# A change to a kernel

A Trainium2 kernel in raw Bass. Each change is traced through the code before it is run; then its result is given, and at the end why.

## The inputs

From the reference program:

~~~python
D_MODEL = 1024
BATCH = 1
SEQ = 512
DEPTH = 2
DEC_BATCH = 8
DEC_SEQ = 16
PAST_LEN = 512
CHUNK = 64
N_MIXERS = 2
N_ATTN_LAYERS = (DEPTH + 1) // 2
N_SSM_LAYERS = DEPTH // 2
N_HEADS = 16
HEAD_DIM = D_MODEL // N_HEADS
N_KV_HEADS = 4
GQ = N_HEADS // N_KV_HEADS
IDX_HEADS = 8
IDX_DIM = 64
TOPK_MAX = 256
QBLOCK = 128
IDX_SCALE = (IDX_HEADS * IDX_DIM) ** -0.5
ATTN_SCALE = HEAD_DIM ** -0.5
ATTN_IN_COLS = N_HEADS * HEAD_DIM + 2 * N_KV_HEADS * HEAD_DIM + IDX_HEADS * IDX_DIM + IDX_DIM + IDX_HEADS
NUM_BUCKETS = 32
MAX_DISTANCE = 128
EXPAND = 2
D_INNER = EXPAND * D_MODEL
SSM_HEAD_DIM = 64
SSM_HEADS = D_INNER // SSM_HEAD_DIM
SSM_GROUPS = 8
HEADS_PER_GROUP = SSM_HEADS // SSM_GROUPS
D_STATE = 128
D_CONV = 4
CONV_DIM = D_INNER + 2 * SSM_GROUPS * D_STATE
SSM_IN_COLS = D_INNER + CONV_DIM + SSM_HEADS
D_FF = 4 * D_MODEL
EPS = 1e-6
kernel_name = 'dsa_mamba2_streaming_hybrid_step'
~~~

The reference program's inputs, by name, type and shape:

~~~text
x_prompt: float32 [1, 512, 1024]
x_sample: float32 [8, 16, 1024]
cache_k: float32 [1, 8, 512, 4, 64]
cache_v: float32 [1, 8, 512, 4, 64]
cache_idx_k: float32 [1, 8, 512, 64]
state_conv: float32 [1, 8, 3, 4096]
state_ssm: float32 [1, 8, 32, 64, 128]
rel_bias: float32 [32, 16]
norm_mix: float32 [2, 1024]
norm_ffn: float32 [2, 1024]
norm_final: float32 [1024]
attn_w_in: float32 [1, 1024, 2120]
attn_w_o: float32 [1, 1024, 1024]
ssm_w_in: float32 [1, 1024, 6176]
ssm_conv_w: float32 [1, 4, 4096]
ssm_conv_b: float32 [1, 4096]
ssm_dt_bias: float32 [1, 32]
ssm_a_log: float32 [1, 32]
ssm_d: float32 [1, 32]
ssm_norm: float32 [1, 2048]
ssm_w_out: float32 [1, 2048, 1024]
mlp_w_up: float32 [2, 1024, 4096]
mlp_w_down: float32 [2, 4096, 1024]
~~~

## The kernel

This version passes the check below. Parts that the changes do not touch are left out, as marked.

~~~python
import math
import numpy as np
import concourse.bass as bass
from concourse import mybir
F32 = mybir.dt.float32
F32R = mybir.dt.float32r
BF16 = mybir.dt.bfloat16
ACT = mybir.ActivationFunctionType
ALU = mybir.AluOpType
AX = mybir.AxisListType
P = 128
D = 1024
KC = D // P
SEQ = 512
DB, DS, PAST = 8, 16, 512
T = SEQ + DB * DS
# ... lines 17 to 19 left out
IH, ID = 8, 64
KEYS_S = PAST + DS
# ... lines 22 to 31 left out
SH, SG, HPG, DSTATE, DCONV = 32, 8, 4, 128, 4
# ... lines 33 to 37 left out
LOWEST = -3.0e38
REL0 = -(PAST + DS - 1)
NREL = 656
B_QI, B_KI, B_K, B_V, B_Q = 0, 4, 5, 7, 9
B_O = 17
B_MLP0 = B_O + 8
B_DT = B_MLP0 + 64
B_SSM = B_DT + 1
# ... lines 46 to 48 left out
def shape_constants():
# ... lines 50 to 61 left out
    sel = np.zeros((P, DS), np.float32)
# ... lines 63 to 71 left out
def build(nc, A, O, S):
    base = [16512]
    top = nc.sbuf_usable_end
    def at(name, shape, dt, offset):
        size = int(np.prod(shape[1:])) * (2 if dt == BF16 else 4)
        assert offset + size <= top, (name, offset + size, top)
        return nc.alloc_sbuf_tensor_at(name, list(shape), dt, offset=offset)
# ... lines 79 to 83 left out
    def sem(name):
        if name not in sems:
            sems[name] = nc.alloc_semaphore(name)
        return sems[name]
    xT = sb("xT", [P, KC, T])
    b1_at = base[0]
    b1H = sb("b1H", [P, KC, T], F32R); b1L = sb("b1L", [P, KC, T], F32R)
# ... lines 91 to 99 left out
    ident, tri, bdtri = cst[:, 0:128], cst[:, 128:256], cst[:, 256:384]
    after, bdafter, blk = cst[:, 384:512], cst[:, 512:640], cst[:, 640:648]
    sel = sb("sel", [P, DS])
# ... lines 103 to 110 left out
    psum = nc.alloc_psum_tensor("psum", [P, 8, 512], F32)
    def bank(i, n=512, k=1):
        return psum[:, i, 0:n] if k == 1 else psum[:, i:i + k, :].rearrange("p a b -> p (a b)")[:, 0:n]
# ... lines 114 to 122 left out
    mm_done = sem("mm_done")
    out_free = sem("out_free")
# ... lines 125 to 129 left out
    class Block:
        def __init__(self, c, v=0):
            self.c, self.v = c, v
            self.slot, self.n, self.use = c % 2, c + 2 * v, c // 2 + v
            self.first = isinstance(v, int) and c + 2 * v < 2
    def settled(eng):
        eng.sem_inc(passed, 1)
    def load_slab(sp, b, src):
        if not b.first:
            sp.wait_ge(w_lo, b.n - 1)
            if not isinstance(b.v, int):
                settled(sp)
        for s, d in src:
            sp.dma_start(d(W[:, b.slot]), s).then_inc(w_landed[b.slot], 16)
# ... lines 144 to 147 left out
    def split_hi(act, b, by_four=0):
        act.wait_ge(w_landed[b.slot], 32 * (b.use + 1 + by_four))
        if not b.first:
            act.wait_ge(mm_done, b.n - 1)
        act.activation(WH[:, b.slot], W[:, b.slot], ACT.Copy).then_inc(w_hi, 1)
    def split_lo(dve, b):
        dve.wait_ge(w_hi, b.n + 1)
        dve.tensor_tensor(WL[:, b.slot], W[:, b.slot], WH[:, b.slot].bitcast(F32),
                          ALU.subtract).then_inc(w_lo, 1)
    def multiply(pe, b, RH, RL, m=P, ready=None, between=None):
        pe.wait_ge(w_lo, b.n + 1)
        if not b.first:
            pe.wait_ge(out_free, b.n - 1)
# ... lines 161 to 167 stand in the diff
                    last = pe.matmul(psum[0:m, 2 * b.slot + h, 0:TH], w[:, b.slot, k, 0:m],
                                     r[:, k, h * TH:(h + 1) * TH],
                                     start=(k == 0 and i == 0), stop=(k == KC - 1 and i == 2))
        last.then_inc(mm_done, 1)
    def chunk_act(act, nu, d, g, H, ready):
        n = 8 * nu + d
        act.wait_ge(*ready)
        if H is not None:
            act.activation(H[:, d], xT[:, d], ACT.Copy, scale=vcol[:, g + d:g + d + 1]).then_inc(gx_hi, 1)
# ... lines 177 to 219 left out
    def norm_act_copy(act, nu):
        act.wait_ge(rs_step, 4 * nu + 4)
        act.activation(RS[:, 0:512], bank(5), ACT.Copy).then_inc(rs_ready, 1)
        act.activation(RS[:, 512:T], bank(6, P), ACT.Copy).then_inc(rs_ready, 1)
# ... lines 224 to 230 left out
    qiT = at("qiT", [P, 4, T], F32, b2_at + 20480)
    kT = at("kT", [P, 2, T], F32, b2_at + 30720)
    vT = at("vT", [P, 2, T], F32, b2_at + 35840)
    s1 = [S0]
    def sa(name, shape, dt=F32):
        t = at(name, shape, dt, s1[0])
        s1[0] += (int(np.prod(shape[1:])) * (2 if dt == BF16 else 4) + 31) // 32 * 32
        return t
    OFF = [0, 128, 384, 768]
    NPK = 1280
    biasP = sa("biasP", [P, NH, 256])
    biasS = sa("biasS", [P, 2, KEYS_S])
    cfar = sa("cfar", [P, NH])
    maskP = sa("maskP", [P, NPK], BF16)
# ... lines 245 to 250 stand in the diff
    wiT = sa("wiT", [P, T])
    wtok = sa("wtok", [P, 4, IH])
    wcol = sa("wcol", [P, DB])
# ... lines 254 to 276 stand in the diff
    osm = at("osm", [P, 2, P], F32, sq_at + 4224 + 1280 + 1024)
    def slab_g1(b):
        w = A["attn_w_in"][0]
        if b < B_KI:
            return slab(w, 0, O_QI + P * b)
        if b == B_KI:
            return slab(w, 0, O_KI, ID + IH)
        if b < B_Q:
            return slab(w, 0, O_K + P * (b - B_K))
        c = b - B_Q
        h = 8 * (c // 4) + c % 4
        wv = w.rearrange("(k p) c -> p k c", p=P)
        return [(wv[:, :, h * HD:(h + 1) * HD], lambda t: t[:, :, 0:HD]),
                (wv[:, :, (h + 4) * HD:(h + 5) * HD], lambda t: t[:, :, HD:P])]
    def slab_o(c0):
        wv = A["attn_w_o"][0].rearrange("(a g j d) c -> a g d j c", a=2, g=2, j=4)
        return [(wv[a, g, :, :, bass.ds(c0, P)], lambda t, a=a, g=g: t[64 * g:64 * g + 64, 4 * a:4 * a + 4])
                for a in range(2) for g in range(2)]
# ... lines 295 to 302 left out
    wi_out = sem("wi_stored"); wi_col = sem("wi_columns_landed")
    wt_turn = sem("wi_turned"); wt_rdy = sem("wi_ready")
    iq = sem("index_products"); ir = sem("index_relu"); isum = sem("index_sums")
    ki_in = [sem("cached_ki_landed0"), sem("cached_ki_landed1")]
    it = sem("cached_ki_turned"); ik = sem("cached_ki_copied"); ip = sem("index_new_copied")
    iqs = sem("sample_index_products"); iR = sem("sample_index_weighted")
# ... lines 309 to 315 stand in the diff
    ex = sem("exp_done"); tp = sem("probs_turned"); pte = sem("probs_copied"); pv = sem("pv_done")
    oe = sem("heads_normalized"); rv = sem("sums_inverted"); ot = sem("heads_turned")
    oth = sem("heads_hi"); otl = sem("heads_lo")
    kp_in = [sem("cached_kv_landed0"), sem("cached_kv_landed1")]
    ptn = sem("probs_copied_past"); qz = sem("sample_q_zeroed")
# ... lines 321 to 326 stand in the diff
        dve.wait_ge(mm_done, b.n + 1)
        xd = xT[:, d] if isinstance(d, int) else xT[:, bass.ds(d, 1)].rearrange("p o t -> p (o t)")
        dve.tensor_tensor(halves(xd), out_all(b.slot), halves(xd), ALU.add).then_inc(out_free, 1)
    def at_chunk(t, m):
        return t[:, m] if isinstance(m, int) else t[:, bass.ds(m, 1)].rearrange("p o t -> p (o t)")
    def mlp_quarters(eng, quarter):
        quarter(0)
        with eng.Fori(1, 3) as q:
            quarter(q)
        quarter(3)
    def mlp_sp(sp, B, layer, stop=None):
# ... lines 338 to 345 left out
    def mlp_pe(pe, B, layer, nu):
        def quarter(q):
            n0 = 32 * layer + 8 * q
            first = isinstance(q, int) and q == 0
# ... lines 350 to 362 left out
    def mlp_act(act, B, layer, nu, g, last):
        def up(b, n, m, first=False):
# ... lines 365 to 370 left out
        def quarter(q):
            n0 = 32 * layer + 8 * q
# ... lines 373 to 394 left out
    def mlp_dve(dve, B, layer, nu, g, last):
        def up(b, n, m, first=False):
# ... lines 397 to 406 left out
        def quarter(q):
            n0 = 32 * layer + 8 * q
# ... lines 409 to 588 left out
    def ssm_pe_steps(pe, g, u):
        E, L = (g is not None), (u is not None)
        mid = [[] for _ in range(6)]; end = [[] for _ in range(6)]
# ... lines 592 to 613 left out
    def ssm_group_pe(pe, g, u, extra=None):
        mid, end = ssm_pe_steps(pe, g, u)
# ... lines 616 to 683 left out
    def mask_cb(dve, g):
        dve.wait_ge(tCB, g + 1)
        wait(dve, wps, g)
        dve.tensor_tensor(cbm[:, 0:SEQ].rearrange("p (t l) -> p t l", l=P), bank(6).rearrange("p (t l) -> p t l", l=P),
                          tri.unsqueeze(1).broadcast_to([P, 4, P]), ALU.mult).then_inc(cbs, 1)
        dve.tensor_tensor(cbm[:, SEQ:T], psum[:, 7, 0:P], bdtri, ALU.mult).then_inc(cbs, 1)
    def x_tok(dve, g, p):
# ... lines 691 to 694 left out
        for dst, f in ((xdt, dt_t), (xddt, ddt)):
            v = f[:, :, bass.ds(4 * g + 2 * p, 2)]
# ... lines 697 to 707 stand in the diff
        wait(dve, gnw, 5 * u)
        dve.tensor_copy(gs5[:, 3], psum[:, 7, 256:256 + NT]).then_inc(gsc, 1)
# ... lines 710 to 734 left out
    def y_scaled(dve, u):
        dve.wait_ge(tSPR, u + 1)
        for p in range(2):
            dve.scalar_tensor_tensor(Yg[:, p], Yg[:, p], vcol[:, bass.ds(40 + 2 * u + p, 1)], bank(6, T, 2),
                                     ALU.mult, ALU.mult).then_inc(yo, 1)
    def ssm_group_dve(dve, g, u):
        L = u is not None
# ... lines 742 to 759 left out
        if L:
# ... lines 761 to 764 left out
        z_evac(dve, g, 0)
        if L:
            copy_sums(dve, u)
        x_tok(dve, g, 0)
# ... lines 769 to 777 stand in the diff
        n = [0]
        def step(ins, wait_last=True):
# ... lines 780 to 803 left out
    def silu_rows(act, g, j):
# ... lines 805 to 814 left out
        act.activation(dst[:, 0:SEQ], conv_out[:, s, 0:SEQ], ACT.Silu, bias=bias).then_inc(silu, 1)
# ... lines 816 to 818 left out
    def copy_prev(act, u, p):
        act.wait_ge(tPV, 2 * u + p + 1)
        wait(act, tY, 2 * u)
        act.activation(prevT[:, p].rearrange("p b n -> p (b n)"), bank(6, 1024, 2), ACT.Copy).then_inc(pvc, 1)
    def copy_states(act, u):
        act.wait_ge(tSF, u + 1)
        wait(act, sp_st, 16 * u)
        act.activation(stf[:].rearrange("p q n -> p (q n)"), psum[:, 5, 0:256], ACT.Copy).then_inc(sfc, 1)
# ... lines 827 to 830 left out
    def decays(act, g):
# ... lines 832 to 836 left out
        for h in range(2):
            r = slice(64 * h, 64 * h + 64)
            act.activation(EXp[r], v[r, :, h], ACT.Exp).then_inc(exq, 1)
        act.activation(dec[:], bc[:, :, 0:SEQ].rearrange("p h (t l) -> p h t l", l=P)[:, :, :, P - 1], ACT.Exp).then_inc(exq, 1)
# ... lines 841 to 850 stand in the diff
        last.then_inc(ep, 1)
    def exp_w(act, u):
        act.wait_ge(ep, u + 1)
        act.activation(Wm[:], Wm[:], ACT.Exp, scale=-1.0).then_inc(ee, 1)
    def ssm_group_act(act, g, u):
        L = u is not None
        b0 = lambda j: Block(B_SSM + j + 2, 3 * g)
        if L:
            copy_prev(act, u, 0)
        split_hi(act, b0(0), 4)
# ... lines 861 to 868 left out
        if g_is_first(g):
            act.wait_ge(acm, 1)
            act.activation(acs_row[:], bank(5, T, 2)[0:SH], ACT.Copy).then_inc(acs, 1)
            act.activation(acs_t[:].rearrange("p t h -> p (t h)"), psum[:, 4, 0:160], ACT.Copy).then_inc(acs, 1)
# ... lines 873 to 879 left out
        split_hi(act, b0(3), 4)
# ... lines 881 to 884 left out
        act.activation(Btok[:], bank(4, T, 2), ACT.Copy).then_inc(bt_, 1)
        if L:
            square_y(act, u, 1)
        split_hi(act, b0(4), 4)
        act.wait_ge(out_free, (Block(B_SSM + 4, 3 * g)).n + 1)
        act.activation(sz[:, 0], sz[:, 0], ACT.Silu).then_inc(zs, 1)
# ... lines 891 to 898 stand in the diff
    def pad_rows(pool, g, j):
        m, s, c = 4 * g + j, j % 2, conv_chunk(g, j)
        wait(pool, cvs, 4 * m - 4)
        settled(pool)
        pool.tensor_copy(raw[:, s, 3 + SEQ:NR].rearrange("p (b i) -> p b i", b=DB)[:, :, 0:3],
                         conv_old[:, :, bass.ds(c, 1)].rearrange("p (b r) o -> p b (r o)", r=3)).then_inc(pads, 1)
    def keep_rows(pool, g, j):
        m, s, c = 4 * g + j, j % 2, conv_chunk(g, j)
        pool.wait_ge(out_free, Block(B_SSM + j, 3 * g).n + 1)
        settled(pool)
        pool.tensor_copy(conv_new[:, 0:24, bass.ds(c, 1)].rearrange("p (b r) o -> p b (r o)", r=3),
                         raw[:, s, 3 + SEQ:NR].rearrange("p (b i) -> p b i", b=DB)[:, :, DS:])
        pool.tensor_copy(conv_new[:, 24:27, bass.ds(c, 1)].rearrange("p r o -> p (r o)"),
                         raw[:, s, SEQ:SEQ + 3]).then_inc(tails, 1)
    def skip_rows(pool, g, p):
# ... lines 914 to 916 left out
        pool.tensor_tensor(Ysum[:, p], xs[:, p], dcol[:, bass.ds(2 * g + p, 1)].broadcast_to([P, T]), ALU.mult).then_inc(yds, 1)
# ... lines 918 to 926 left out
    def ssm_group_pool(pool, g, u):
        L = u is not None
# ... lines 929 to 980 left out
    def ssm_group_sp(sp, g, u):
        L, last = u is not None, isinstance(g, int) and g == SG - 1
# ... lines 983 to 1028 left out
    def y_split_dve(dve, k):
        H, L = (b2H, b2L) if k < 8 else (b1H, b1L)
# ... lines 1031 to 1113 left out
    def tail_pe(pe):
# ... lines 1115 to 1123 left out
        multiply(pe, Block(B_DT), b2H, b2L, ready=(gx_lo, 16))
# ... lines 1125 to 1130 left out
        mid, end = ssm_pe_steps(pe, None, SG - 1)
        for d in range(KC):
            multiply(pe, Block(B_OUT + d), b2H, b2L, ready=(y_lo, 0) if d == 0 else None,
                     between=(lambda d=d: run(mid[d])) if d < 6 and mid[d] else None)
# ... lines 1135 to 1259 left out
    with nc.Block() as block:
        @block.sync
        def _(sp):
# ... lines 1263 to 1266 left out
            sp.dma_start(x_stage[:, 0:4], A["x_prompt"][0].rearrange("(t p) d -> p t d", p=P)).then_inc(x_in, 16)
            sp.dma_start(x_stage[:, 4], A["x_sample"].rearrange("b i d -> (b i) d")).then_inc(x_in, 16)
# ... lines 1269 to 1272 left out
            sp.dma_start(v_stage[:, 1], A["ssm_conv_w"][0].rearrange("t (r c) -> (t r) c", c=P)).then_inc(c_in, 16)
            sp.dma_start(v_stage[0:32, 2], A["ssm_conv_b"].rearrange("l (r c) -> (l r) c", c=P)).then_inc(c_in, 16)
            sp.dma_start(oh_stage[:], A["c_onehot"]).then_inc(c_in, 16)
            sp.dma_start(rb_stage[:], A["rel_bias"]).then_inc(c_in, 16)
            load_slab(sp, Block(0), slab_g1(0))
            load_slab(sp, Block(1), slab_g1(1))
            sp.dma_start(rep_stage[:], A["c_rep"].rearrange("p (b r) -> p b r", b=DB)).then_inc(rep_in, 16)
            sp.wait_ge(tb_sb, 1)
            sp.dma_start(S["bias"], tb_stage[:].unsqueeze(1).broadcast_to([NH, DS, NREL])).then_inc(tb_out, 16)
# ... lines 1282 to 1288 left out
            for gj in range(8):
                sp.dma_start(biasS[DS * gj:DS * gj + DS],
                             skew(bt, gj * DS * NREL + DS - 1,
                                  [[NREL - 1, DS], [8 * DS * NREL, 2], [1, KEYS_S]])).then_inc(bias_in, 16)
            sp.dma_start(cfar[:], skew(A["rel_bias"], (NB_ // 2 - 1) * NH, [[0, P], [1, NH]])).then_inc(bias_in, 16)
            for b in range(2, 7):
                load_slab(sp, Block(b), slab_g1(b))
            sp.wait_ge(out_free, 5)
            sp.wait_ge(ki_ev, 1)
            sp.dma_start(kiT[64:128], kiT[0:64]).then_inc(ki_dup, 16)
            sp.dma_start(S["wi"], wiT[64:72, SEQ:T]).then_inc(wi_out, 16)
            sp.wait_ge(wi_out, 16)
            for par in range(2):
                for j in range(4):
# ... lines 1303 to 1332 stand in the diff
                sp.dma_start(O[name + "_prompt"].rearrange("l b (t p) h d -> p (l b t) (h d)", p=P),
                             kvtok[:, 0:4, lo:lo + 256]).then_inc(store, 16)
# ... lines 1335 to 1340 left out
            sp.wait_ge(mk, 28)
            def load_kv(i, s):
# ... lines 1343 to 1347 left out
                sp.dma_start(VN[:, s], S["vs"][bass.ds(2 * DS * i + DS * s, DS), :]).then_inc(kp_in[s], 16)
# ... lines 1349 to 1356 left out
        def _(pool):
# ... lines 1358 to 1360 left out
            pool.tensor_copy(identb[:], ident).then_inc(ident_rdy, 1)
# ... lines 1362 to 1365 left out
            pool.wait_ge(out_free, 5)
# ... lines 1367 to 1375 left out
            with pool.Fori(0, DB) as b:
# ... lines 1377 to 1388 left out
                pool.tensor_copy(repst[:], rep[:, bass.ds(b, 1), :].rearrange("p o r -> p (o r)")).then_inc(skq, 1)
            tail_pool(pool)
        @block.tensor
        def _(pe):
            pe.sem_inc(iqs, 1)
            pe.sem_inc(isl, 1)
            pe.wait_ge(c_in, 160)
            for n, (rows, col) in enumerate(((56, 0), (P, 64), (32, 192))):
                pe.transpose(psum[:, 4, col:col + rows], v_stage[0:rows, n], ident[0:rows, 0:rows]).then_inc(v_turn, 1)
# ... lines 1398 to 1413 left out
            multiply(pe, Block(1), b1H, b1L)
            pe.wait_ge(tb_sb, 1)
            norm_pe_spread(pe, 0)
            for b in range(2, 7):
                multiply(pe, Block(b), b1H, b1L, ID + IH if b == B_KI else P)
            pe.wait_ge(out_free, 5)
            for t in range(4):
                last = pe.transpose(psum[:, 7, 8 * t:8 * t + 8], wiT[64:72, t * P:(t + 1) * P], ident[64:72, 64:72])
# ... lines 1422 to 1462 stand in the diff
                if t >= 2:
                    pe.wait_ge(kve, t - 1)
                for n in range(4):
                    src = (kT, vT)[n // 2]
                    last = pe.transpose(psum[:, 4 + t % 2, n * P:(n + 1) * P], src[:, n % 2, t * P:(t + 1) * P], ident)
                last.then_inc(kvt, 1)
            for t in range(NT):
                last = pe.transpose(psum[:, 6, t * ID:(t + 1) * ID], kiT[0:64, t * P:(t + 1) * P], ident[0:64, 0:64])
            last.then_inc(kvt, 1)
# ... lines 1472 to 1477 stand in the diff
                          start=True, stop=False)
                pe.matmul(psum[:, u % 4, 0:n], identb[:], maskP[:, OFF[t]:OFF[t] + n],
                          start=False, stop=True).then_inc(qk, 1)
            def turn(u):
                a, t, j, gp = UNITS[u]
# ... lines 1483 to 1485 left out
                for q in range(t + 1):
                    last = pe.transpose(psum[:, 4 + u % 2, q * P:(q + 1) * P], PR[:, u % 4, q * P:(q + 1) * P], ident)
                last.then_inc(tp, 1)
            def weigh(u):
                a, t, j, gp = UNITS[u]
# ... lines 1491 to 1493 left out
                g = 2 * a + gp
                for q in range(t + 1):
                    last = pe.matmul(psum[:, 6, (2 * j + gp) * HD:(2 * j + gp + 1) * HD],
# ... lines 1497 to 1499 left out
            def turn_heads(w):
                pe.wait_ge(oe, w + 1)
                if w:
                    pe.wait_ge(otl, w)
# ... lines 1504 to 1511 stand in the diff
                logits(u)
            for u in range(NU):
# ... lines 1514 to 1541 left out
            def turn_probs(b, a):
# ... lines 1543 to 1550 left out
                pe.transpose(psum[0:DS, 7, 256:384], PRS[:, a, PAST:KEYS_S], ident).then_inc(tp, 1)
# ... lines 1552 to 1573 left out
                    sample_logits(b + 1)
                turn_sample_heads(b)
# ... lines 1576 to 1581 stand in the diff
            sample_stream(0, 0, 0)
            sample_stream(1, 1, 0)
            with pe.Fori(1, DB // 2 - 1) as i:
# ... lines 1585 to 1588 left out
            pe.wait_ge(otl, NU // 8 + DB)
            tail_pe(pe)
# ... lines 1591 to 1596 stand in the diff
            act.wait_ge(ident_rdy, 2)
            for d in range(KC):
                chunk_act(act, 0, d, 0, b1H, (x_ready, d + 1))
            norm_act_sqrt(act, 0)
# ... lines 1601 to 1628 stand in the diff
                act.activation(kvtok[:, t], bank(4 + t % 2), ACT.Copy).then_inc(kve, 1)
            def exp(u):
# ... lines 1631 to 1634 left out
                act.activation(PR[:, u % 4, 0:n], PR[:, u % 4, 0:n], ACT.Exp, bias=nmx[:, u // 8 % 2, u % 8:u % 8 + 1],
                               accum_out=sums[:, u // 8 % 2, u % 8:u % 8 + 1]).then_inc(ex, 1)
            def copy_turned(u):
# ... lines 1638 to 1641 left out
                act.activation(PT[:, u % 2, 0:n], bank(4 + u % 2, n), ACT.Copy).then_inc(pte, 1)
            def heads_hi(w):
                a, t = w // 4, w % 4
                act.wait_ge(ot, w + 1)
                act.activation(b1H[:, 4 * a:4 * a + 4, t * P:(t + 1) * P],
                               bank(7).rearrange("p (j q) -> p j q", j=4), ACT.Copy).then_inc(oth, 1)
# ... lines 1648 to 1655 left out
            def sample_keys(b):
                act.wait_ge(skt, 2 * b + 1)
                act.wait_ge(qk, NU + 2 * b)
                act.activation(kpT[:, 0, 0:PAST], bank(6), ACT.Copy).then_inc(ske, 1)
            def sample_exp(b):
                for a in range(2):
                    act.wait_ge(neg, NU + 2 * b + a + 1)
                    act.activation(PRS[:, a], PRS[:, a], ACT.Exp, bias=nmx[:, 0, a:a + 1],
                                   accum_out=sums[:, 0, a:a + 1]).then_inc(ex, 1)
# ... lines 1665 to 1680 left out
        def _(dve):
            dve.sem_inc(iR, 1)
            split_lo(dve, Block(0))
            split_lo(dve, Block(1))
            for n, (dst, n0, w) in enumerate(((vcol[:], 0, 56), (cw[:].rearrange("p t r -> p (t r)"), 64, P), (cb_[:], 192, 32))):
                dve.wait_ge(v_turn, 3)
                dve.tensor_copy(dst, psum[:, 4, n0:n0 + w]).then_inc(v_rdy, 1)
# ... lines 1688 to 1697 left out
            def scaled(b, dst, scale=None, rows=slice(0, P)):
                if scale is None:
                    return dve.tensor_tensor(halves(dst), out_all(b.slot, rows), halves(RS[rows]), ALU.mult)
                return dve.scalar_tensor_tensor(halves(dst), out_all(b.slot, rows), scale, halves(RS[rows]),
                                                ALU.mult, ALU.mult)
            for n in range(7):
                b = Block(n)
                dve.wait_ge(mm_done, n + 1)
                if n < B_KI:
                    scaled(b, qiT[:, n]).then_inc(out_free, 1)
                elif n == B_KI:
                    scaled(b, kiT[0:64], None, slice(0, 64)).then_inc(ki_ev, 1)
                    scaled(b, wiT[64:72], IDX_SCALE, slice(64, 72)).then_inc(out_free, 1)
                else:
                    scaled(b, kT[:, n - B_K]).then_inc(out_free, 1)
                split_lo(dve, Block(n + 2))
# ... lines 1714 to 1720 stand in the diff
                if h == 0:
                    dve.tensor_scalar(SC[:, o:o + m], relu_[:, n % 2, 0:m], wtok[:, t, 0:1], None, ALU.mult).then_inc(isum, 1)
                else:
# ... lines 1724 to 1770 stand in the diff
                dst = maskP[:, OFF[q + 1]:OFF[q + 1] + m] if q < 3 else maskS[:]
                if q:
                    dve.wait_ge(mk, 7 * q)
                dve.tensor_scalar(gt[:, 0:m], sc, thr, 0.0, ALU.is_gt, ALU.add, accum_out=c).then_inc(mk, 1)
                dve.wait_ge(mk, 7 * q + 1)
                dve.tensor_scalar(need, c, -1.0, float(KTOP[q]), ALU.mult, ALU.add).then_inc(mk, 1)
                dve.tensor_scalar(eq[:, 0:m], sc, thr, None, ALU.is_equal).then_inc(mk, 1)
                dve.wait_ge(mk, 7 * q + 3)
                dve.tensor_tensor_scan(ceq[:, 0:m], ones[:].broadcast_to([P, m]), eq[:, 0:m], 0.0,
                                       ALU.mult, ALU.add).then_inc(mk, 1)
                dve.wait_ge(mk, 7 * q + 4)
                dve.scalar_tensor_tensor(eq[:, 0:m], ceq[:, 0:m], need, eq[:, 0:m], ALU.is_le, ALU.mult).then_inc(mk, 1)
                dve.wait_ge(mk, 7 * q + 5)
                dve.tensor_tensor(gt[:, 0:m], gt[:, 0:m], eq[:, 0:m], ALU.add).then_inc(mk, 1)
                dve.wait_ge(mk, 7 * q + 6)
                dve.tensor_scalar(dst, gt[:, 0:m], -1.0, -NEG, ALU.add, ALU.mult).then_inc(mk, 1)
            dve.memset(maskP[:, 0:P], 0.0).then_inc(mk0, 1)
            dve.wait_ge(mk0, 4)
            dve.memset(maskP[0:64, 64:128], NEG).then_inc(mk0, 1)
# ... lines 1790 to 1792 left out
                    dve.wait_ge(kve, t)
                dve.tensor_copy(kvtok[:, t], bank(4 + t % 2)).then_inc(kve, 1)
# ... lines 1795 to 1800 stand in the diff
                mx, nm = nmx[:, u // 8 % 2, u % 8:u % 8 + 1], None
                dve.wait_ge(qk, u + 1)
                if u >= 4:
                    dve.wait_ge(tp, u - 3)
                init = LOWEST
                if far > 0:
                    dve.tensor_tensor_reduce(PR[:, u % 4, 0:far], psum[:, u % 4, 0:far],
                                             cfar[:, h:h + 1].broadcast_to([P, far]), 1.0, LOWEST, ALU.add, ALU.max,
                                             accum_out=mxf[:, u % 2:u % 2 + 1]).then_inc(mf, 1)
                    dve.wait_ge(mf, sum(v[1] >= 2 for v in UNITS[:u + 1]))
                    init = mxf[:, u % 2:u % 2 + 1]
                near = max(far, 0)
                n = P * (t + 1) - near
                dve.tensor_tensor_reduce(PR[:, u % 4, near:near + n], psum[:, u % 4, near:near + n],
                                         biasP[:, h, 256 - n:256], 1.0, init, ALU.add, ALU.max,
                                         accum_out=mxv[:, u % 2:u % 2 + 1]).then_inc(ttr, 1)
                dve.wait_ge(ttr, u + 1)
                dve.tensor_scalar(mx, mxv[:, u % 2:u % 2 + 1], -1.0, None, ALU.mult).then_inc(neg, 1)
            mf = sem("far_max")
            def copy_turned(u):
                n = P * (UNITS[u][1] + 1)
                dve.wait_ge(tp, u + 1)
                if u:
                    dve.wait_ge(pte, u)
                if u >= 2:
                    dve.wait_ge(pv, u - 1)
                dve.tensor_copy(PT[:, u % 2, 0:n], bank(4 + u % 2, n)).then_inc(pte, 1)
            def normalize(w):
                dve.wait_ge(ex, 8 * w + 8)
                dve.reciprocal(rinv[:], sums[:, w % 2]).then_inc(rv, 1)
# ... lines 1831 to 1834 left out
                dve.tensor_tensor(Osb[:].rearrange("p j g d -> p (j g) d"), bank(6).rearrange("p (h d) -> p h d", d=HD),
                                  rinv[:].unsqueeze(2).broadcast_to([P, 8, HD]), ALU.mult).then_inc(oe, 1)
            def heads_lo(w):
                a, t = w // 4, w % 4
                dve.wait_ge(oth, w + 1)
                sl = (slice(0, P), slice(4 * a, 4 * a + 4), slice(t * P, (t + 1) * P))
# ... lines 1841 to 1849 stand in the diff
                    copy_turned(u)
                if u % 8 == 0 and u:
# ... lines 1852 to 1856 left out
            def sample_keys(b):
                dve.wait_ge(skt, 2 * b + 2)
                dve.wait_ge(qk, NU + 2 * b)
                dve.tensor_copy(kpT[:, 1, 0:PAST], bank(6)).then_inc(ske, 1)
            def sample_max(b):
                for a in range(2):
# ... lines 1863 to 1865 left out
                    dve.tensor_tensor_reduce(PRS[:, a], bank(2 * a, KEYS_S, 2), biasS[:, a], 1.0, LOWEST,
                                             ALU.add, ALU.max, accum_out=mxv[:, a:a + 1]).then_inc(ttr, 1)
                    dve.wait_ge(ttr, NU + 2 * b + a + 1)
                    dve.tensor_scalar(nmx[:, 0, a:a + 1], mxv[:, a:a + 1], -1.0, None, ALU.mult).then_inc(neg, 1)
# ... lines 1870 to 1874 left out
            def sample_normalize(b):
                dve.wait_ge(ex, NU + 2 * b + 2)
                dve.reciprocal(rinv[:, 0:2], sums[:, 0, 0:2]).then_inc(rv, 1)
# ... lines 1878 to 1880 left out
                dve.tensor_tensor(osm[:], psum[:, 7, 0:256].rearrange("p (a d) -> p a d", a=2),
                                  rinv[:, 0:2].unsqueeze(2).broadcast_to([P, 2, P]), ALU.mult).then_inc(oe, 1)
# ... lines 1883 to 1915 left out
_SCRATCH = [("y", (DI, T)), ("acs", (SH, T)), ("bias", (NH, DS, NREL)), ("wi", (IH, P)), ("scores", (P, KEYS_S)), ("vs", (P, 256))]
def kernel(**inputs):
# ... lines 1918 to 1923 left out
    A = {n: nc.dram_tensor(n, a.shape, F32, kind="ExternalInput").ap() for n, a in arrays.items()}
    O = {n: nc.dram_tensor(n, s, F32, kind="ExternalOutput").ap() for n, s in _OUTS}
    S = {n: nc.dram_tensor("scratch_" + n, s, F32, kind="Internal").ap() for n, s in _SCRATCH}
# ... lines 1927 to 1929 left out
~~~

## The check

Each version is built for the chip and then run in the instruction-level simulator with its race detector on. The run must end, and the outputs must be finite and agree with the reference within bounds. A version can fail by a data race, a semaphore race, a deadlock, NaN or inf, wrong values, a read of memory that it has not written, or a refusal by the build. The simulator fills memory that was never written with NaN and refuses most reads of bytes that still belong to an earlier tile.

## Change 1, to the kernel above

~~~diff
--- before.py
+++ after.py
@@ -161,7 +161,9 @@
         for k in range(KC):
             if ready:
                 pe.wait_ge(ready[0], ready[1] + k + 1)
-            if between and k == 4:
+            if isinstance(between, list):
+                between[k]()
+            elif between and k == 4:
                 between()
             for i, (w, r) in enumerate(((WH, RH), (WH, RL), (WL, RH))):
                 for h in range(2):
@@ -245,6 +247,13 @@
     maskS = sa("maskS", [P, KEYS_S], BF16)
     kiT = sa("kiT", [P, T])
     g2 = s1[0]
+    SC = sa("SC", [P, NPK - 128 + KEYS_S])
+    gt = sa("gt", [P, KEYS_S]); eq = sa("eq", [P, KEYS_S]); ceq = sa("ceq", [P, KEYS_S])
+    m8 = sa("m8", [P, 4, 8])
+    cnt = sa("cnt", [P, 4, 2])
+    WKs = sa("WKs", [P, KEYS_S])
+    VP = at("VP", [P, 2, 4, 256], F32, g2)
+    g3 = s1[0]
     KI = sa("KI", [P, 2, 4, 2, ID])
     kiP = sa("kiP", [P, KEYS_S])
     qist = sa("qist", [P, 4, DS])
@@ -254,23 +263,19 @@
     relu_ = sa("relu_", [P, 2, SEQ])
     Rs = sa("Rs", [P, KEYS_S])
     selo = sa("selo", [DS, 2, KEYS_S])
-    SC = sa("SC", [P, NPK - 128 + KEYS_S])
-    WK = sa("WK", [P, NPK - 128 + KEYS_S])
-    m8 = sa("m8", [P, 4, 8])
-    cnt = sa("cnt", [P, 4, 2])
-    gt = sa("gt", [P, KEYS_S]); eq = sa("eq", [P, KEYS_S]); ceq = sa("ceq", [P, KEYS_S])
+    WK = sa("WK", [P, NPK - 128])
     SPAN = [(0, 256), (256, 384), (640, 512), (1152, KEYS_S)]
     KTOP = [TOP_P, TOP_P, TOP_P, TOP_S]
-    s1[0] = g2
+    s1[0] = g3
     PR = sa("PR", [P, 4, SEQ])
     PT = sa("PT", [P, 2, 640])
     Osb = sa("Osb", [P, GQ, 2, HD])
     kvtok = sa("kvtok", [P, NT, 512])
-    VP = sa("VP", [P, 2, 4, 256])
     KP = at("KP", [P, 2, 4, 256], F32, b2_at + 20480)
     VN = at("VN", [DS, 2, 256], F32, b2_at + 35840)
-    nmx = sa("nmx", [P, 2, 8]); mxv = sa("mxv", [P, 2]); mxf = sa("mxf", [P, 2]); sums = sa("sums", [P, 2, 8]); rinv = sa("rinv", [P, 8])
-    PRS = at("PRS", [P, 2, KEYS_S], F32, g2)
+    nmx = sa("nmx", [P, 2, 8]); mxv = sa("mxv", [P, 2]); mxf = sa("mxf", [P, 2])
+    sums = sa("sums", [P, 2, 8]); rinv = sa("rinv", [P, 8])
+    PRS = at("PRS", [P, 2, KEYS_S], F32, g3)
     kpT = at("kpT", [P, 2, KEYS_S], F32, sq_at)
     kitok = at("kitok", [P, NT, ID], F32, sq_at + 4224)
     qst = at("qst", [P, 2, P], F32, sq_at + 4224 + 1280)
@@ -309,7 +314,7 @@
     isl = sem("sample_index_selected"); isc = sem("sample_index_copied")
     iss = [sem("sample_scores_stored0"), sem("sample_scores_stored1")]
     ss_in = sem("sample_scores_landed")
-    tk = sem("top_k_step"); mk = sem("mask_step"); mk0 = sem("first_mask_step")
+    tk = sem("top_k_step"); tks = sem("sample_top_k_step"); mk = sem("mask_step"); mk0 = sem("first_mask_step")
     kvt = sem("kv_turned"); kve = sem("kv_copied"); store = sem("stores_done")
     vs_out = sem("new_values_stored")
     qk = sem("logit_products"); ttr = sem("logits_ready"); neg = sem("negmax_ready")
@@ -321,6 +326,7 @@
     skt = sem("cached_k_turned"); ske = sem("cached_k_copied"); skq = sem("sample_q_copied")
     UNITS = [(a, t, j, gp) for a in range(2) for t in range(4) for j in range(4) for gp in range(2)]
     NU = len(UNITS)
+    LAST_PAIR = 3
     NIU = 24
     a_sq = sem("mlp_squared"); a_hi = sem("mlp_hi"); a_lo = sem("mlp_lo")
     def add_to_x(dve, b, d):
@@ -697,11 +703,13 @@
             dve.tensor_tensor(dst[:, p].rearrange("p (t h d) -> p t h d", h=2, d=64),
                               bank(4 + 2 * p, T, 2).rearrange("p (t h d) -> p t h d", h=2, d=64),
                               v.unsqueeze(3).broadcast_to([P, NT, 2, 64]), ALU.mult).then_inc(xt, 1)
-    def z_evac(dve, g, p):
+    def z_evac(dve, g, p, then=None):
         b = Block(B_SSM + 4 + p, 3 * g)
         dve.wait_ge(mm_done, b.n + 1)
         wait(dve, gates, 2 * g)
         dve.tensor_tensor(halves(sz[:, p]), out_all(b.slot), halves(RS[:]), ALU.mult).then_inc(out_free, 1)
+        if then:
+            then()
         split_lo(dve, Block(b.c + 2, b.v))
     def copy_sums(dve, u):
         dve.wait_ge(tSUM, u + 1)
@@ -769,9 +777,7 @@
         x_tok(dve, g, 1)
         if L:
             group_newton(dve, u)
-        z_evac(dve, g, 1)
-        if L:
-            y_scaled(dve, u)
+        z_evac(dve, g, 1, (lambda: y_scaled(dve, u)) if L else None)
         prompt_states(dve, g)
     def dt_dve(dve):
         v, e, q, p = (dts[:, i] for i in range(4))
@@ -841,10 +847,12 @@
     def group_sqrt(act, u):
         act.wait_ge(gsc, u + 1)
         act.activation(gs5[:, 0], gs5[:, 3], ACT.Sqrt, scale=1.0 / 256, bias=eps[:]).then_inc(gst, 1)
-    def exponents(act, g):
+    def exponents(act, g, halfway):
         act.wait_ge(exq, 3 * g + 3)
         act.wait_ge(acs, 3)
         for h in range(HPG):
+            if h == 2:
+                halfway()
             for t in range(NT):
                 last = act.activation(Wm[:, h, t * P:(t + 1) * P], bc[:, h, t * P:(t + 1) * P], ACT.Relu,
                                       scale=-1.0, bias=acs_t[:, t, bass.ds(4 * g + h, 1)])
@@ -891,8 +899,7 @@
         if L:
             group_sqrt(act, u)
         decays(act, g)
-        exponents(act, g)
-        split_hi(act, b0(5), 4)
+        exponents(act, g, lambda: split_hi(act, b0(5), 4))
         exp_w(act, g)
         act.wait_ge(out_free, (Block(B_SSM + 5, 3 * g)).n + 1)
         act.activation(sz[:, 1], sz[:, 1], ACT.Silu).then_inc(zs, 1)
@@ -1303,30 +1310,35 @@
                     sp.dma_start(wcol[64 * par + 16 * j:64 * par + 16 * j + 16],
                                  skew(S["wi"], (2 * j + par) * P, [[1, DS], [DS, DB]]),
                                  allow_slow_non_contiguous=True).then_inc(wi_col, 16)
+            def load_ki(b):
+                if b >= 2:
+                    sp.wait_ge(it, b - 1)
+                for twin in range(2):
+                    sp.dma_start(KI[:, b % 2, :, twin], A["cache_idx_k"][0, b].rearrange(
+                        "(q p) d -> p q d", p=P)).then_inc(ki_in[b % 2], 16)
+            def store_scores(b):
+                sp.wait_ge(isc, 2 * b + 4)
+                sp.dma_start(S["scores"][DS * b:DS * b + DS, :], selo[:, b % 2]).then_inc(iss[b % 2], 16)
             load_slab(sp, Block(7), slab_g1(7))
             load_slab(sp, Block(8), slab_g1(8))
-            def load_ki(i, s):
-                for twin in range(2):
-                    sp.dma_start(KI[:, s, :, twin], A["cache_idx_k"][0][bass.ds(2 * i + s, 1)].rearrange(
-                        "o (q p) d -> p (o q) d", p=P)).then_inc(ki_in[s], 16)
-            def store_scores(i, s):
-                sp.wait_ge(isc, 4 * i + 2 * s + 4)
-                sp.dma_start(S["scores"][bass.ds(2 * DS * i + DS * s, DS), :], selo[:, s]).then_inc(iss[s], 16)
-            load_ki(0, 0)
-            load_ki(0, 1)
-            with sp.Fori(0, DB // 2 - 1) as i:
-                for s in range(2):
-                    store_scores(i, s)
-                    load_ki(i + 1, s)
-            for s in range(2):
-                store_scores(DB // 2 - 1, s)
+            load_ki(0)
+            load_ki(1)
+            for n in range(3):
+                load_slab(sp, Block(B_Q + n), slab_g1(B_Q + n))
+            for b in range(DB):
+                n = B_Q + b + 3
+                if n < B_O:
+                    load_slab(sp, Block(n), slab_g1(n))
+                elif n < B_O + 2:
+                    load_slab(sp, Block(n), slab_o(P * (n - B_O)))
+                if b:
+                    store_scores(b - 1)
+                if b + 2 < DB:
+                    load_ki(b + 2)
+            store_scores(DB - 1)
             for s in range(2):
                 sp.wait_ge(iss[s], 16 * (DB // 2 + 1))
             sp.dma_start(SC[:, 1152:1152 + KEYS_S], S["scores"]).then_inc(ss_in, 16)
-            for b in range(9, 17):
-                load_slab(sp, Block(b), slab_g1(b))
-            load_slab(sp, Block(B_O), slab_o(0))
-            load_slab(sp, Block(B_O + 1), slab_o(P))
             sp.wait_ge(kve, 6)
             sp.dma_start(S["vs"], kvtok[:, 4, 256:512]).then_inc(vs_out, 16)
             for name, lo in (("k", 0), ("v", 256)):
@@ -1422,41 +1434,52 @@
             last.then_inc(wt_turn, 1)
             pe.wait_ge(ki_dup, 16)
             pe.wait_ge(rs_ready, 2)
-            for n in range(NIU):
-                t, h = n // IH + 1, n % IH
-                if n >= 3:
-                    pe.wait_ge(ir, n - 2)
-                r = slice(64 * (h % 2), 64 * (h % 2) + 64)
-                pe.matmul(psum[:, 4 + n % 3, 0:P * (t + 1)], qiT[r, h // 2, t * P:(t + 1) * P],
-                          kiT[r, 0:P * (t + 1)], start=True, stop=True).then_inc(iq, 1)
+            def index_units(n0, n1):
+                for n in range(n0, n1):
+                    t, h = n // IH + 1, n % IH
+                    if n >= 3:
+                        pe.wait_ge(ir, n - 2)
+                    r = slice(64 * (h % 2), 64 * (h % 2) + 64)
+                    pe.matmul(psum[:, 4 + n % 3, 0:P * (t + 1)], qiT[r, h // 2, t * P:(t + 1) * P],
+                              kiT[r, 0:P * (t + 1)], start=True, stop=True).then_inc(iq, 1)
+            for s in range(2):
+                multiply(pe, Block(B_V + s), b1H, b1L,
+                         between=[(lambda k=8 * s + k: index_units(3 * k // 2, 3 * (k + 1) // 2)) for k in range(KC)])
             pe.wait_ge(ir, NIU)
             pe.wait_ge(wt_rdy, 1)
-            with pe.Fori(0, DB // 2) as i:
+            def turn_ki(i, s):
+                pe.wait_ge(ki_in[s], 32 * i + 32)
+                pe.wait_ge(ik, 2 * i + s + 1)
+                for q in range(4):
+                    last = pe.transpose(psum[:, 4, q * P:(q + 1) * P], KI[:, s, q].rearrange("p n d -> p (n d)"), ident)
+                last.then_inc(it, 1)
+            def index_sample(b):
+                pe.wait_ge(ik, b + 2)
+                pe.wait_ge(ip, 2 * b + 2)
+                pe.wait_ge(iR, b + 1)
+                pe.wait_ge(isc, 2 * b + 2)
+                settled(pe)
+                for par in range(2):
+                    r = slice(64 * par, 64 * par + 64)
+                    pe.matmul(psum[r, 5, 0:512], qist[r], kiP[r, 0:512], start=True, stop=True)
+                    last = pe.matmul(psum[r, 6, 0:DS], qist[r], kiP[r, 512:KEYS_S], start=True, stop=True)
+                last.then_inc(iqs, 1)
+            def sum_heads(b):
+                pe.wait_ge(iR, b + 2)
+                pe.matmul(psum[0:DS, 7, 0:512], sel[:], Rs[:, 0:512], start=True, stop=True)
+                pe.matmul(psum[0:DS, 6, 32:32 + DS], sel[:], Rs[:, 512:KEYS_S], start=True, stop=True).then_inc(isl, 1)
+            def q_pair(i, first=False):
+                def mid(s):
+                    turn_ki(i, s)
+                    if not (first and s == 0):
+                        sum_heads(2 * i + s - 1)
                 for s in range(2):
-                    b = 2 * i + s
-                    pe.wait_ge(ki_in[s], 32 * i + 32)
-                    pe.wait_ge(isc, 2 * b + 2)
-                    for q in range(4):
-                        last = pe.transpose(psum[:, 4, q * P:(q + 1) * P],
-                                            KI[:, s, q].rearrange("p n d -> p (n d)"), ident)
-                    last.then_inc(it, 1)
-                    pe.wait_ge(ik, b + 1)
-                    pe.wait_ge(ip, 2 * b + 2)
-                    pe.wait_ge(iR, b + 1)
-                    settled(pe)
-                    for par in range(2):
-                        r = slice(64 * par, 64 * par + 64)
-                        pe.matmul(psum[r, 5, 0:512], qist[r], kiP[r, 0:512], start=True, stop=True)
-                        last = pe.matmul(psum[r, 6, 0:DS], qist[r], kiP[r, 512:KEYS_S], start=True, stop=True)
-                    last.then_inc(iqs, 1)
-                    pe.wait_ge(iR, b + 2)
-                    pe.matmul(psum[0:DS, 7, 0:512], sel[:], Rs[:, 0:512], start=True, stop=True)
-                    pe.matmul(psum[0:DS, 4, 0:DS], sel[:], Rs[:, 512:KEYS_S], start=True, stop=True).then_inc(isl, 1)
-            for b in range(7, 9):
-                multiply(pe, Block(b), b1H, b1L)
-            with pe.Fori(0, 4) as i:
-                for s in range(2):
-                    multiply(pe, Block(B_Q + s, i), b1H, b1L)
+                    multiply(pe, Block(B_Q + s, i), b1H, b1L, between=lambda: mid(s))
+                    index_sample(2 * i + s)
+            q_pair(0, True)
+            with pe.Fori(1, 4) as i:
+                q_pair(i)
+            sum_heads(DB - 1)
             pe.wait_ge(out_free, 17)
             pe.wait_ge(isc, 2 * DB + 2)
             for t in range(NT):
@@ -1472,6 +1495,8 @@
             def logits(u):
                 a, t, j, gp = UNITS[u]
                 n, r = P * (t + 1), slice(64 * gp, 64 * gp + 64)
+                if a == 0 and t and j == 0 and gp == 0:
+                    pe.wait_ge(mk, 7 * t)
                 if u >= 4:
                     pe.wait_ge(ttr, u - 3)
                 pe.matmul(psum[:, u % 4, 0:n], qG[r, 4 * a + j, t * P:(t + 1) * P], kT[r, a, 0:n],
@@ -1504,8 +1529,7 @@
                 for j in range(4):
                     last = pe.transpose(psum[:, 7, j * P:(j + 1) * P], Osb[:, j].rearrange("p g d -> p (g d)"), ident)
                 last.then_inc(ot, 1)
-            pe.wait_ge(mk, 28)
-            pe.wait_ge(mk0, 2)
+            pe.wait_ge(mk0, 5)
             pe.wait_ge(ident_rdy, 4)
             pe.wait_ge(kve, 6)
             for u in range(3):
@@ -1576,6 +1600,7 @@
             pe.wait_ge(pte, NU)
             pe.wait_ge(ttr, NU)
             pe.wait_ge(otl, NU // 8)
+            pe.wait_ge(mk, 28)
             for a in range(2):
                 turn_keys(0, 0, 0, a)
             sample_logits(0)
@@ -1591,6 +1616,7 @@
         @block.scalar
         def _(act):
             act.sem_inc(isc, 2)
+            act.sem_inc(ik, 1)
             split_hi(act, Block(0))
             split_hi(act, Block(1))
             act.wait_ge(v_rdy, 3)
@@ -1601,28 +1627,40 @@
             norm_act_copy(act, 0)
             for b in range(2, 9):
                 split_hi(act, Block(b))
-            for n in range(NIU):
+            def index_relu(n):
                 t = n // IH + 1
                 act.wait_ge(iq, n + 1)
                 if n >= 2:
                     act.wait_ge(isum, n - 1)
                 act.activation(relu_[:, n % 2, 0:P * (t + 1)], psum[:, 4 + n % 3, 0:P * (t + 1)],
                                ACT.Relu).then_inc(ir, 1)
-            with act.Fori(0, DB // 2) as i:
+            for n in range(NIU):
+                if n in (10, 22):
+                    split_hi(act, Block(9 + n // 22))
+                index_relu(n)
+            def copy_ki(b):
+                act.wait_ge(it, b + 1)
+                act.wait_ge(iqs, b + 1)
+                act.activation(kiP[:, 0:PAST], bank(4), ACT.Copy).then_inc(ik, 1)
+            def copy_scores(i, s):
+                act.wait_ge(isl, 2 * i + s + 2)
+                act.wait_ge(iss[s], 16 * i + 16)
+                act.activation(selo[:, s, 0:512], psum[0:DS, 7, 0:512], ACT.Copy).then_inc(isc, 1)
+                act.activation(selo[:, s, 512:KEYS_S], psum[0:DS, 6, 32:32 + DS], ACT.Copy).then_inc(isc, 1)
+            def q_pair(i, first=False):
                 for s in range(2):
-                    b = 2 * i + s
-                    act.wait_ge(it, b + 1)
-                    act.wait_ge(iqs, b + 1)
-                    act.activation(kiP[:, 0:PAST], bank(4), ACT.Copy).then_inc(ik, 1)
-                    act.wait_ge(isl, b + 2)
-                    act.wait_ge(iss[s], 16 * i + 16)
-                    act.activation(selo[:, s, 0:512], psum[0:DS, 7, 0:512], ACT.Copy).then_inc(isc, 1)
-                    act.activation(selo[:, s, 512:KEYS_S], psum[0:DS, 4, 0:DS], ACT.Copy).then_inc(isc, 1)
-            with act.Fori(0, 4) as i:
-                for s in range(2):
-                    split_hi(act, Block(B_Q + s, i))
-            split_hi(act, Block(B_O), 1)
-            split_hi(act, Block(B_O + 1), 1)
+                    copy_ki(2 * i + s)
+                    if s:
+                        copy_scores(i, 0)
+                    elif not first:
+                        copy_scores(i - 1, 1)
+                    b = Block(B_Q + 2 + s, i)
+                    split_hi(act, b, 1 if i is LAST_PAIR else 0)
+            q_pair(0, True)
+            with act.Fori(1, 3) as i:
+                q_pair(i)
+            q_pair(LAST_PAIR)
+            copy_scores(3, 1)
             for t in range(1, NT, 2):
                 act.wait_ge(kvt, t + 1)
                 act.wait_ge(kve, t)
@@ -1714,7 +1752,7 @@
             dve.wait_ge(wt_turn, 1)
             dve.tensor_copy(wtok[:].rearrange("p t h -> p (t h)"), psum[:, 7, 0:32]).then_inc(wt_rdy, 1)
             dve.wait_ge(wt_rdy, 1)
-            for n in range(NIU):
+            def index_sum(n):
                 t, h = n // IH + 1, n % IH
                 o, m = SPAN[t - 1]
                 dve.wait_ge(ir, n + 1)
@@ -1724,47 +1762,45 @@
                     dve.wait_ge(isum, n)
                     dve.scalar_tensor_tensor(SC[:, o:o + m], relu_[:, n % 2, 0:m], wtok[:, t, h:h + 1],
                                              SC[:, o:o + m], ALU.mult, ALU.add).then_inc(isum, 1)
-            dve.wait_ge(wi_col, 128)
-            with dve.Fori(0, DB) as b:
-                dve.wait_ge(iqs, b + 2)
-                dve.wait_ge(isl, b + 1)
-                dve.tensor_scalar(Rs[:], bank(5, KEYS_S, 2), 0.0, wcol[:, bass.ds(b, 1)], ALU.max, ALU.mult).then_inc(iR, 1)
+            for n in range(NIU):
+                if n in (10, 22):
+                    b = B_V + n // 22
+                    dve.wait_ge(mm_done, b + 1)
+                    scaled(Block(b), vT[:, b - B_V]).then_inc(out_free, 1)
+                    split_lo(dve, Block(b + 2))
+                index_sum(n)
             for q in range(3):
                 o, m = SPAN[q]
                 dve.wait_ge(isum, 24)
                 dve.memset(SC[0:64, o + m - CHUNK:o + m], LOWEST).then_inc(mk0, 1)
-            for q in range(4):
+            for q in range(3):
                 o, m = SPAN[q]
                 dve.wait_ge(mk0, 3)
-                if q == 3:
-                    dve.wait_ge(ss_in, 16)
                 dve.tensor_copy(WK[:, o:o + m], SC[:, o:o + m]).then_inc(tk, 1)
             def top_round(r):
-                for k in range(8):
-                    o, m = SPAN[k % 4]
-                    dve.wait_ge(tk, 8 * r + k + 1)
+                for k in range(6):
+                    o, m = SPAN[k % 3]
+                    dve.wait_ge(tk, 6 * r + k + 1)
                     settled(dve)
-                    if k < 4:
+                    if k < 3:
                         dve.max(m8[:, k], WK[:, o:o + m]).then_inc(tk, 1)
                     else:
-                        dve.match_replace(WK[:, o:o + m], m8[:, k - 4], WK[:, o:o + m], LOWEST).then_inc(tk, 1)
-            for n in range(7, 9):
-                dve.wait_ge(mm_done, n + 1)
-                scaled(Block(n), vT[:, n - B_V]).then_inc(out_free, 1)
-                split_lo(dve, Block(n + 2))
+                        dve.match_replace(WK[:, o:o + m], m8[:, k - 3], WK[:, o:o + m], LOWEST).then_inc(tk, 1)
+            def weigh_index(b):
+                dve.wait_ge(iqs, b + 2)
+                dve.wait_ge(isl, b + 1)
+                dve.tensor_scalar(Rs[:], bank(5, KEYS_S, 2), 0.0, wcol[:, bass.ds(b, 1)], ALU.max, ALU.mult).then_inc(iR, 1)
+            dve.wait_ge(wi_col, 128)
             with dve.Fori(0, 4) as i:
                 for s in range(2):
                     b = Block(B_Q + s, i)
+                    top_round(4 * i + 2 * s)
                     dve.wait_ge(mm_done, b.n + 1)
                     scaled(b, qG[:, bass.ds(2 * i + s, 1)].rearrange("p o t -> p (o t)"), ATTN_SCALE).then_inc(out_free, 1)
                     split_lo(dve, Block(B_Q + 2 + s, i))
-                    top_round(4 * i + 2 * s)
+                    weigh_index(2 * i + s)
                     top_round(4 * i + 2 * s + 1)
-            o, m = SPAN[3]
-            dve.wait_ge(tk, 132)
-            dve.max(m8[:, 3], WK[:, o:o + m]).then_inc(tk, 1)
-            dve.wait_ge(tk, 133)
-            for q in range(4):
+            def make_mask(q):
                 o, m = SPAN[q]
                 thr = m8[:, q, (KTOP[q] - 1) % 8:(KTOP[q] - 1) % 8 + 1]
                 sc, c, need = SC[:, o:o + m], cnt[:, q, 0:1], cnt[:, q, 1:2]
@@ -1795,6 +1831,15 @@
             dve.wait_ge(kvt, 6)
             dve.wait_ge(kve, 5)
             dve.tensor_copy(kitok[:].rearrange("p t d -> p (t d)"), bank(6, NT * ID)).then_inc(kve, 1)
+            dve.wait_ge(tk, 99)
+            def sample_top(k):
+                dve.wait_ge(*((tks, k) if k else (ss_in, 16)))
+                if k == 0:
+                    dve.tensor_copy(WKs[:], SC[:, 1152:1152 + KEYS_S]).then_inc(tks, 1)
+                elif k % 2:
+                    dve.max(m8[:, 3], WKs[:]).then_inc(tks, 1)
+                else:
+                    dve.match_replace(WKs[:], m8[:, 3], WKs[:], LOWEST).then_inc(tks, 1)
             def maxed(u):
                 a, t, j, gp = UNITS[u]
                 h, far = 8 * a + 4 * gp + j, P * (t - 1)
@@ -1841,9 +1886,17 @@
                 dve.tensor_tensor(b1L[sl], bank(7).rearrange("p (j q) -> p j q", j=4), b1H[sl].bitcast(F32),
                                   ALU.subtract).then_inc(otl, 1)
             dve.wait_ge(bias_in, 272)
+            make_mask(0)
             for u in range(3):
                 maxed(u)
             for u in range(NU):
+                if u in (6, 14):
+                    make_mask(1 + u // 14)
+                if 16 <= u < 50:
+                    sample_top(u - 16)
+                if u == 52:
+                    dve.wait_ge(tks, 34)
+                    make_mask(3)
                 if u + 3 < NU:
                     maxed(u + 3)
                 if u % 2 == 0:
~~~

### Trace

1. The diff, in order.
   - `multiply`: `between` may be a list, called once per k.
   - SBUF map: `SC`, `gt`, `eq`, `ceq`, `m8`, `cnt` and new `WKs` move to g2. `VP` is laid over them. `KI`…`WK` and `PR`…`rinv` start at g3, and `WK` shrinks to 1152 columns.
   - Semaphore `tks`; constant `LAST_PAIR`.
   - `z_evac` and `exponents` take callbacks.
   - SP: slabs 9 to 18, cached-key loads and score stores are interleaved.
   - PE: index units go inside blocks 7 and 8; samples go inside blocks 9 to 16; sums for the last 16 keys move from bank 4 to bank 6, columns 32:48.
   - PE: logits wait on `mk`.
   - ACT: `ik` starts at 1; splits and copies are interleaved.
   - DVE: three spans in `top_round`, `sample_top` and `make_mask` deferred, the `ss_in` wait moved.

2. Index units. `between[k]` covers units 3k//2 up to 3(k+1)//2: 0 to 11 in block 7 and 12 to 23 in block 8, all 24. They write banks 4 to 6, while the products use banks 2,3 and then 0,1. Can ACT's `split_hi(Block(9))` at n=10 deadlock? It needs `mm_done` 8. Unit 11, the last in block 7, needs `ir` 9, and relus 0 to 9 have run. At n=22, block 8's unit 23 needs `ir` 21, and relus 0 to 21 have run. DVE stops at the same n after sums 0 to 9 and 0 to 21, while relu 9 needs `isum` 8 and relu 21 needs 20. No cycle.

3. Sample pipeline on PE. Step 0: block 9, `turn_ki(0,0)` needs `ik` 1 (the initial increment). `index_sample(0)` needs `ik` 2, `iR` 1, `isc` 2. Step 1: `turn_ki(0,1)` needs `ik` 2, so bank 4 has been read; `sum_heads(0)` needs `iR` 2, so DVE has left banks 5 and 6. `index_sample(1)` needs `isc` 4, so banks 6 and 7 are read out. Last: `sum_heads(7)` needs `iR` 9 and follows `index_sample(7)`, which waited `isc` 16. The banks are guarded.

4. Can the four queues lock? At step j, ACT does `copy_ki(j)`, `copy_scores` for j-1, then `split_hi` of block 11+j. Slab 11+j is issued in SP trip j-1 and needs `w_lo` j+10, given by DVE step j-2. PE block 9+j needs `w_lo` j+10, the same split. The store of sample j-3, needed by `copy_scores` of j-1 on the same slot, is in SP trip j-2, and its preceding slab needs DVE step j-3. For j=7, block 18 has `use` 9: slot 0 holds nine two-DMA slabs and one four-DMA slab, 352 = 32*(9+1+1), and `i is LAST_PAIR` is true for the plain 3. Everything points backwards.

5. `KI` slots: `load_ki(2)` waits `it` 1, after the transposes that waited `ki_in[0]` 32; the next threshold is 64. No two generations are in flight on one count.

6. New top-k: `tk` is 3 + 6*16 = 99, matching the wait. `tks` runs one copy plus 33 steps: k=0 copy, odd k 1..33 gives 17 max operations, even k gives 16 replacements. `wait_ge(tks, 34)` agrees, and the 17 rounds match the former 16 plus the final `dve.max`. `mk` thresholds stay 7q, with masks 0, 1, 2 made before logits for t=1,2,3 need 7, 14, 21. Unit 8 is the first with t=1 and needs `mk` 7, already there. Unit 16 needs 14: `maxed(16)` comes at u=13, after `make_mask(1)` at u=6. Unit 24's `maxed` comes at u=21, after `make_mask(2)` at u=14. Closed.

7. `VP` covers g2+0 to 8192, over `SC` (6720 bytes) and part of `gt`. SP waits `mk` 28 before `load_kv`, and the last mask step makes 28. Closed.

8. Overlays at g3, in bytes. `KI` 0–4096, `kiP` –6208, `qist` –6464, `wiT` –9024, `wtok` –9152, `wcol` –9184, `relu_` –13280, `Rs` –15392, `selo` –19616, `WK` –24224. Second set: `PR` –8192, `PT` –13312, `Osb` –15360, `kvtok` –25600. So `kvtok[:,1]` is 17408–19456 and `selo[:,1]` is 17504–19616 on partitions 0 to 15: they share bytes. `kvtok[:,2]` and later rows cover `WK`.

9. Are the last `WK` replacements ordered before `kvtok`? The `tk` 99 wait comes after the copies. Between them DVE waits `mk0` 4, raised by a memset queued behind the last `match_replace`. The Trainium skill calls the VectorE queue strict FIFO, so that wait stands behind them. This closes reasonably well.

10. Is `selo` finished being read before `kvtok` is written? Its last readers are the DMAs of `store_scores(6)` and `store_scores(7)`. Before, DVE did `dve.wait_ge(ss_in, 16)` before its copy of `WK`, hence before any `kvtok` copy, and ACT's copy of t=1 waited `kve` 1 behind it. `ss_in` followed SP's wait for `iss` 80. Now `ss_in` is waited only in `sample_top(0)`, at u=16.

11. What remains before `kvtok[:,1]`: ACT waits `kvt` 2 and `kve` 1. PE's `kvt` follows `out_free` 17 and `isc` 18. `isc` 18 says ACT has finished writing `selo[:,1]`; SP issues `store_scores(7)` on that same 18. Thus the DMA read of `selo[:,1]` and the chain PE transposes, ACT write start from one event. ACT's last `iss[1]` wait is 64 in `copy_scores(3,1)`, covering samples 1, 3, 5 only; `iss` 80 is waited by SP alone. Some DVE lines ahead of the t=0 copy are left out, but the `kve` wait there and all printed waits are before the DMA's completion, and the moved `ss_in` was the only join shown. The Trainium skill, on DMA, makes the full semaphore count the evidence of completion; no engine here has it. `kvtok[:,0]` over `selo[:,0]` (from 15392) is likewise unordered against `store_scores(6)`.

12. `z_evac`'s callback moves `y_scaled` ahead of `split_lo`; `exponents` moves `split_hi` of block 15-type slabs earlier. Both splits depend on a finished earlier block and on a landed slab; `y_scaled` waits `tSPR`, whose exact PE position is left out, so nothing is concluded there.

13. Forecast: the pipeline counts close, but the `ss_in` move removes the only order between the final score-store DMAs and the `kvtok` copies over `selo`. A race detector sees that pair on every schedule. The outcome expected is a data race in SBUF.

Verdict before the run: it fails with a data race (chance of passing: 7 in 100).

### Result

The version failed with a data race.

~~~text
RaceCondition: Single-core race (core 0)
WRITE(kvtok_108) without proper synchronization with prior op READ(selo_103) that updates sample_scores_stored0 to 80, but this WRITE only waited on sample_scores_stored0 >= 64. The prior op is SDMA packets on HWDGE queue of SP (qSPDynamicHW) engines 0,1,2,3,4,5,6,7,8,9,10,11,12,13,14,15 (#105 on engine 0).
Prior Instruction I-312 :  SP DMACopy wait:S[sample_index_copied]>=16 out=[dt.float32@scratch_scores_set+50688:[[528, 16], [1, 528]]] in=[dt.float32@selo_103_set:[[1056, 16], [1, 528]]] queue=qSPDynamicHW mode=Copy oob_is_err=True cce_op=AluOpType.bypass single_packet=False ant_dge_precooked=True  update:S[sample_scores_stored0]+=16
Current Instruction I-11419 : DVE TensorCopy wait:S[kv_turned]>=1 out=[dt.float32@kvtok_108_set:[[2560, 128], [1, 512]]] in=[dt.float32@psum_set+2048:[[4096, 128], [1, 512]]]  update:S[kv_copied]++1
~~~

## Trying a fix

Steps 10 and 11 found it: `sample_scores_stored0` at 80 belongs to the prior DMA I-312 reading `selo_103`; the DVE write to `kvtok_108` knows only 64. A repair must supply DVE both slots' 80. The misplaced `tk` 99 wait moves ahead too.

~~~diff
--- before.py
+++ after.py
@@ -1824,4 +1824,7 @@
             dve.wait_ge(mk0, 4)
             dve.memset(maskP[0:64, 64:128], NEG).then_inc(mk0, 1)
+            dve.wait_ge(tk, 99)
+            for s in range(2):
+                dve.wait_ge(iss[s], 16 * (DB // 2 + 1))
             for t in range(0, NT, 2):
                 dve.wait_ge(kvt, t + 1)
@@ -1832,5 +1835,4 @@
             dve.wait_ge(kve, 5)
             dve.tensor_copy(kitok[:].rearrange("p t d -> p (t d)"), bank(6, NT * ID)).then_inc(kve, 1)
-            dve.wait_ge(tk, 99)
             def sample_top(k):
                 dve.wait_ge(*((tks, k) if k else (ss_in, 16)))
~~~

DVE sees both 80s before its first `kvtok` copy, and ACT's copy of t=1 inherits them through `kve` 1. The stores need only `isc`, from ACT, so no cycle is visible; `tk` 99 is already queued on DVE. `ss_in` stays deferred. The remaining risk is a later fault that the race hid, likely around the early `y_scaled`, whose PE side is left out. Chance of passing: 80 in 100.

The patched version passed the check.

The pass confirms that waiting for both counts cures the fault; it was not run on a chip. `iss[1]` 80 stands before t=0, though of the two `selo` slots `kvtok[:,0]` meets only `selo[:,0]`. So "must supply DVE both slots' 80" is too strong: ACT could wait for `iss[1]` 80 before its copy of t=1, and DVE's copy of t=2 waits for `kve` 2 behind that copy. The `tk` move is untested alone; step 9 had an order. "The stores need only `isc`" is false: `load_slab` of block 18, ahead in SP's queue, needs DVE's `w_lo` 17, raised before the new waits.

## Why change 1 failed

The full semaphore count shows that a DMA is finished, as the Trainium skill states on DMA; a count that releases the store says nothing of its read. Before the change, `dve.wait_ge(ss_in, 16)` ahead of the `WK` copy carried that completion, since SP issues the `ss_in` load after both `iss` reach 80. On a chip the store could read `kvtok` values as scores; the timing is not run.

The trace in hindsight. The forecast was right, and steps 10 and 11 decided it. Step 11 puts `kvtok[:,1]` against `store_scores(7)` first; the message names the pair it puts second, `kvtok[:,0]` against `store_scores(6)`. The first pair has the same cause and is likely also unordered; the patched version orders both.

Step 12 is false in "block 15-type slabs": the moved split is `b0(5)`, that is c = `B_SSM` + 7 = 97. The byte map of step 8 and the counts 99, 34, 28 and 352 recount correctly.

Steps 11 and 12 touch left-out lines. The failing result settles that none before the `kvtok` copy of t=0 gives DVE slot 0's 80, and the pass that the early `y_scaled`, left open in step 12, does not fail this check.

To carry over. When a change postpones a wait on a DMA that was itself issued after earlier DMAs finished, list every buffer whose last DMA access was ordered only through that wait, and compare byte ranges with each conflicting access now ahead of it.
